# A change to a kernel

A Trainium2 kernel in raw Bass. Each change is traced through the code before it is run; then its result is given, and at the end why.

## The inputs

From the reference program:

~~~python
D_MODEL = 1024
BATCH = 1
SEQ = 256
DEPTH = 2
N_EVEN = (DEPTH + 1) // 2
N_ODD = DEPTH // 2
N_SUB = 3
RMS_EPS = 1e-6
FFN_RES = 0.5
D_FF = ((8 * D_MODEL // 3 + 127) // 128) * 128
POOL_WINDOWS = (2, 4, 8, 16)
POOL_GROUPS = len(POOL_WINDOWS)
POOL_DIM = D_MODEL // 2
POOL_GROUP_DIM = POOL_DIM // POOL_GROUPS
D_SSM = D_MODEL
SSD_HEADDIM = 64
SSD_HEADS = D_SSM // SSD_HEADDIM
SSD_GROUPS = 2
D_STATE = 128
CONV_K = 4
CONV_DIM = D_SSM + 2 * SSD_GROUPS * D_STATE
SSD_CHUNK = 128
IN_AB = POOL_DIM + D_SSM + CONV_DIM + SSD_HEADS
OUT_AB = POOL_DIM + D_SSM
MLA_HEADS = 16
QK_NOPE = 64
QK_ROPE = 32
V_DIM = 64
Q_LORA = 768
KV_LORA = 256
IN_MLA = Q_LORA + KV_LORA + QK_ROPE
ROPE_THETA = 10000.0
Q_BLOCK = 128
DEPTH_2 = 1
MEM_LEN = 256
HEAD_DIM = 64
N_HEADS = D_MODEL // HEAD_DIM
N_KV_GROUPS = 4
HEADS_PER_GROUP = N_HEADS // N_KV_GROUPS
CMP_BLOCK = 32
CMP_STRIDE = 16
SEL_BLOCK = 64
SEL_TOP_N = 16
WINDOW = 512
SEL_Q_CHUNK = 16
CONV_CH = D_MODEL
CONV_WIDTH = 31
def setup_inputs(seed=0):
    out = dict(first_inputs(seed))
    for name, value in second_inputs(seed + 1).items():
        if name != "x":
            out[name + "_2"] = value
    return out
def setup_inputs(seed=0):
    import zlib
    import numpy as np
    out = dict(_drawn_inputs(seed))
    spreads = {}
    factors = {'pool_scale': 6.117,
     'ssd_conv_b': 7.591,
     'ssd_d': 8.0,
     'ssd_norm_g': 4.305,
     'mla_q_norm_g': 8.0,
     'mla_kv_norm_g': 8.0,
     'norm_mix_g_2': 6.385,
     'conv_dw_b_2': 11.392,
     'conv_ln_g_2': 23.351,
     'conv_ln_b_2': 21.917,
     'cmp_pos_2': 3.568,
     'norm_x_g_2': 168.146,
     'norm_ffn_g_2': 11.502,
     'final_norm_g_2': 22.836}
    for name, (base, spread) in spreads.items():
        noise = np.random.default_rng([zlib.crc32(name.encode()), seed]).standard_normal(out[name].shape)
        drawn = base * np.exp(spread * noise) if base else spread * noise
        out[name] = __import__('jax').numpy.asarray(drawn.astype(out[name].dtype))
    for name, factor in factors.items():
        out[name] = (out[name] * factor).astype(out[name].dtype)
    return out
~~~

## The kernel

This version passes the check below. Parts that the changes do not touch are left out, as marked.

~~~python
from contextlib import ExitStack
import math
import numpy as np
import concourse.bass as bass
from concourse import mybir
F32 = mybir.dt.float32
F32R = mybir.dt.float32r
I32 = mybir.dt.int32
ALU = mybir.AluOpType
ACT = mybir.ActivationFunctionType
AX = mybir.AxisListType.X
P = 128
# ... lines 13 to 49 left out
def build(nc, a):
    n_stream = N_BLOCKS
    ctx = ExitStack()
    with ctx:
# ... lines 54 to 60 left out
            def up(self, by=1):
                self.n += by
                return by
# ... lines 64 to 66 left out
        x = sb("resid", [P, QT, D])
        t_both = sb("t_both", [P, 2, 12, L], F32R)
        t_hi, t_lo = t_both[:, 0, :, :], t_both[:, 1, :, :]
        tmp = sb("tmp", [P, 2, 512])
# ... lines 71 to 91 left out
        gate_dram = nc.dram_tensor("gate_scratch", [6, D], F32, kind="Internal").ap()
        u_dram = nc.dram_tensor("u_scratch", [HEADS, P, 384], F32, kind="Internal").ap()
        def col(name, i=0, n=1):
            return cols[:, COL[name][0] + i:COL[name][0] + i + n]
        def cs(name, lo=0, hi=None, rows=P):
            s, e = CST[name]
            return cst[0:rows, s + lo:(e if hi is None else s + hi)]
        def sm(name, lo=0, hi=None, rows=slice(0, P)):
            s, e = SML[name]
            return small[rows, s + lo:(e if hi is None else s + hi)]
# ... lines 102 to 111 left out
        V, A, T, G = Count("vector_steps"), Count("scalar_steps"), Count("tensor_steps"), Count("pool_steps")
# ... lines 113 to 128 left out
        block = ctx.enter_context(nc.Block())
        E, VE, TE, GE = nc.scalar, nc.vector, nc.tensor, nc.gpsimd
# ... lines 131 to 150 left out
            def _(act):
                split_hi(act, h)
# ... lines 153 to 156 left out
                def _(dve):
                    split_lo(dve, h)
# ... lines 159 to 161 left out
        def pay_lo():
            while lo_owed:
                h = lo_owed.pop(0)
                @block.vector
                def _(dve):
                    split_lo(dve, h)
# ... lines 168 to 221 left out
        def _(pool):
# ... lines 223 to 230 left out
            GE.memset(relx[32:33, :], NEG).then_inc(G.sem, G.up())
            pool.wait_ge(G.sem, G.n)
            GE.memset(st[:, 60:62], -0.5).then_inc(G.sem, G.up())
            pool.wait_ge(first_in.sem, first_in.n)
            lanes = [cs("ident", 32 * g, 32 * g + 32).unsqueeze(1).to_broadcast([P, 4, 32]) for g in range(4)]
            GE.tensor_tensor(same_lane[:, :, :], lanes[0], lanes[1], ALU.add).then_inc(G.sem, G.up())
            for g in (2, 3):
                pool.wait_ge(G.sem, G.n)
                GE.tensor_tensor(same_lane[:, :, :], same_lane[:, :, :], lanes[g], ALU.add).then_inc(G.sem, G.up())
# ... lines 240 to 243 left out
        modp_first = [modp, tmp[:, 0, :], tmp[:, 1, :], act_s[:, 0, :]]
# ... lines 245 to 311 left out
        def mod_place(pool, c, turns):
# ... lines 313 to 317 left out
            GE.tensor_tensor(modc[:, sl], mod_sum[:, :], cols[:, bl], ALU.add).then_inc(mod_added, 1)
# ... lines 319 to 357 left out
        def normalize(src, dst, src_ready, landed_first=None, scale_after=0):
            pooled = {}
            halves = (slice(0, 512), slice(512, 1024))
            for q in range(QT):
                @block.scalar
                def _(act):
                    act.wait_ge(A.sem, A.n)
                    if landed_first is not None:
                        act.wait_ge(landed_first.sem, landed_first.n)
                    for f, fs in enumerate(halves):
                        act.wait_ge(V.sem, src_ready[q, f])
                        E.activation(dst(q)[:, fs], src(q)[:, fs], ACT.Square, scale=1.0 / 32,
                                       accum_out=st[:, 2 * q + f:2 * q + f + 1]).then_inc(A.sem, A.up())
                @block.gpsimd
                def _(pool):
                    pool.wait_ge(A.sem, A.n)
                    GE.tensor_scalar(st[:, 8 + q:9 + q], st[:, 2 * q:2 * q + 1], st[:, 2 * q + 1:2 * q + 2], EPS,
                                       ALU.add, ALU.add).then_inc(G.sem, G.up())
                    pool.wait_ge(G.sem, G.n)
                    GE.tensor_tensor(st[:, 16 + q:17 + q], st[:, 8 + q:9 + q], st[:, 60:61], ALU.pow).then_inc(G.sem, G.up())
                pooled[q] = G.n
            @block.vector
            def _(dve):
# ... lines 381 to 387 left out
                for q in range(QT):
                    dve.wait_ge(G.sem, pooled[q])
                    for f, fs in enumerate(halves):
                        VE.tensor_scalar(dst(q)[:, fs], src(q)[:, fs], st[:, 16 + q:17 + q], None, ALU.mult).then_inc(V.sem, V.up())
# ... lines 392 to 395 left out
        def _(act):
            for h in range(2):
                split_hi(act, h)
            for half in range(2):
                mod_load(act, half, 3)
# ... lines 401 to 404 left out
        def _(act):
            split_hi(act, 2)
        @block.vector
        def _(dve):
            for c in range(2, PRE):
                mod_products(dve, c, range(KT), first=True)
            split_lo(dve, 2)
# ... lines 412 to 423 left out
        def _(dve):
            dve.wait_ge(mod_cols, PRE)
            VE.tensor_tensor(modc[:, 0:4 * PRE], ps[7][:, :].rearrange("p (a b) -> p a b", b=32)[:, :, 0], col("mod_b", 0, 4 * PRE), ALU.add).then_inc(mod_added, PRE)
        @block.scalar
        def _(act):
            for half in range(2):
                mod_load(act, half, PRE, extra=8 * PRE)
        rstd_diag = ar(XN - 256, QT, P)
        junk = ar(XN, 2 * QT, 512)
        turns_at = {PRE + FG - 1: PRE, PRE + FG: PRE + 1, PRE + 2 * FG: PRE + 2}
        def squares(src, ready, late_mod=None):
            pooled, rooted, diag_at = {}, {}, {}
            start = A.n
            def square(q, f):
# ... lines 438 to 444 stand in the diff
                                   accum_out=st[:, 2 * q + f:2 * q + f + 1]).then_inc(A.sem, A.up())
                pooled[q] = A.n
            def root(q):
                @block.gpsimd
                def _(pool):
                    pool.wait_ge(A.sem, pooled[q])
                    GE.tensor_scalar(st[:, 8 + q:9 + q], st[:, 2 * q:2 * q + 1], st[:, 2 * q + 1:2 * q + 2], EPS,
                                       ALU.add, ALU.add).then_inc(G.sem, G.up())
                    pool.wait_ge(G.sem, G.n)
                    GE.tensor_tensor(st[:, 16 + q:17 + q], st[:, 8 + q:9 + q], st[:, 60:61], ALU.pow).then_inc(G.sem, G.up())
# ... lines 455 to 460 left out
            def _(act):
                act.wait_ge(G.sem, rooted[0])
                E.activation(rstd_diag[:, 0, :], ident, ACT.Copy, scale=st[:, 16:17]).then_inc(A.sem, A.up())
            diag_at[0] = (ready[0, 1], A.n)
            square(1, 1)
            root(1)
            if late_mod is not None:
                @block.vector
                def _(dve):
                    mod_products(dve, late_mod, (6, 7), turns_at[late_mod])
            @block.vector
            def _(dve):
                dve.wait_ge(G.sem, rooted[1])
# ... lines 474 to 480 stand in the diff
                 columns=None, late_mod=None, late_load=False, busy=0,
                 after_squares=None):
            src_ready = ready or {(q, f): V.n for q in range(QT) for f in range(2)}
            by_tokens = bool(segs) and segs[0] == (0, D) and not done
            entry = (V.n, A.n)
            if by_tokens:
                added = dict(src_ready)
                diag_at = squares(src, src_ready, late_mod)
                if after_squares is not None:
# ... lines 490 to 493 left out
            elif segs:
# ... lines 495 to 512 left out
                def _(pool):
                    pool.wait_ge(V.sem, V.n)
                    GE.tensor_tensor(st[:, 16:16 + 2 * n], st[:, 8:8 + 2 * n],
                                       st[:, 60:61].to_broadcast([P, 2 * n]), ALU.pow).then_inc(G.sem, G.up())
# ... lines 517 to 526 left out
            def pair_slot(kt):
                return (tmp if kt < 4 else act_s)[:, (kt // 2) % 2, :]
# ... lines 529 to 539 left out
            def transpose_tile(kt, qs):
                @block.tensor
                def _(pe):
# ... lines 543 to 545 left out
                    if after_squares is not None and in_bank_of[kt] == 5 and qs[0] == 0:
                        pe.wait_ge(A.sem, kept_before)
                    if late_mod is not None and kt == 5 and qs[0] == 1:
# ... lines 549 to 573 left out
            def empty_tile(kt):
                bank, slot = in_bank(kt), pair_slot(kt)[:, (kt % 2) * L:(kt % 2 + 1) * L]
                if kt % 2 == 0:
                    @block.vector
                    def _(dve):
                        dve.wait_ge(T.sem, turned_at[kt])
                        dve.wait_ge(A.sem, entry[1])
                        if columns is not None and kt == 0:
# ... lines 582 to 584 left out
                        if scale is None:
                            VE.tensor_copy(slot, bank).then_inc(V.sem, V.up())
                        elif shift is None:
# ... lines 588 to 591 left out
                else:
                    @block.scalar
                    def _(act):
                        act.wait_ge(T.sem, turned_at[kt])
                        act.wait_ge(V.sem, entry[0])
                        if columns is not None and kt == 1:
                            act.wait_ge(V.sem, columns_at)
                        if scale is None:
                            E.activation(slot, bank, ACT.Copy).then_inc(A.sem, A.up())
                        elif shift is None:
# ... lines 602 to 609 left out
                def _(act):
                    act.wait_ge(V.sem, emptied[kt])
                    act.wait_ge(A.sem, emptied[kt + 1])
                    E.activation(hi2, src2, ACT.Copy).then_inc(A.sem, A.up())
# ... lines 614 to 619 left out
                def _(dve):
                    dve.wait_ge(A.sem, hi_step[kt])
                    VE.tensor_tensor(lo2, src2, hi2.bitcast(F32), ALU.subtract).then_inc(V.sem, V.up())
                kt_ready[kt0 + kt] = kt_ready[kt0 + kt + 1] = (V.n, hi_step[kt])
            if by_tokens:
                for kt in range(n_kt):
                    transpose_tile(kt, (0,))
                if late_mod is not None:
                    @block.tensor
                    def _(pe):
                        pe.wait_ge(V.sem, added[QT - 1, 1])
                        mod_turn(pe, late_mod, place=L)
                    @block.vector
                    def _(dve):
                        mod_add(dve, late_mod, turns_at[late_mod], place=L)
                    if late_load:
                        mod_first(late_mod + 1, place_free=True, halves=(1,))
            if columns is not None:
# ... lines 638 to 657 left out
            def _(dve):
                dve.wait_ge(A.sem, A.n)
                VE.tensor_tensor(t_lo[:, kt:kt + n, :].rearrange("p a b -> p (a b)"), src,
                                   t_hi[:, kt:kt + n, :].rearrange("p a b -> p (a b)").bitcast(F32), ALU.subtract).then_inc(V.sem, V.up())
# ... lines 662 to 664 left out
        def gate_row(kind):
# ... lines 666 to 669 left out
            def _(pool):
                pool.wait_ge(mod_added, min(N_MOD, kind[0] // 4 + 2))
                pool.wait_ge(V.sem, V.n)
                GE.tensor_scalar(gcol[:, :], modc[:, kind[0]:kind[0] + 8], float(kind[1]), None, ALU.mult).then_inc(G.sem, G.up())
# ... lines 674 to 682 left out
        def rows_product(n_kt, width, kt0=0, kind=None, put_off=False, chained=False, tile_of=None):
# ... lines 684 to 693 left out
            for group in groups:
# ... lines 695 to 728 left out
                else:
                    for _ in group:
                        next_split(lo_later=kind is not None and group[0] == n_blk - 3)
# ... lines 732 to 734 left out
        def narrow_product(n, bank, ahead=0):
# ... lines 736 to 763 left out
            def _(act):
# ... lines 765 to 767 left out
                E.activation(tmp[0:n, 0, 0:L], bank[0:n, 0:L], ACT.Copy).then_inc(A.sem, A.up())
# ... lines 769 to 781 left out
        def narrow_turn(n, bank):
            @block.tensor
            def _(pe):
                keep_busy(bank, 3)
                pe.wait_ge(A.sem, A.n)
                for q in range(QT):
                    last = TE.transpose(bank[:, q * n:(q + 1) * n], tmp[0:n, 0, q * P:(q + 1) * P], ident[0:n, 0:n])
                last.then_inc(T.sem, T.up())
        def columns_product(n_tiles, evac, chained=False, shift=0, tile_of=None, early_tiles=0, after=None):
            fresh = turned["at"] == (V.n, A.n)
            tile = tile_of or (lambda k: k)
            for pair in range(n_tiles // 2):
                which = (pair + shift) % 2
                bank = ps[4 + which]
                for half in range(2):
# ... lines 797 to 829 left out
                    if half == 0:
                        next_split()
                        if after is not None:
# ... lines 833 to 837 left out
                if after is not None:
# ... lines 839 to 848 left out
        def ffn(call, n_mod, mod0, residual, next_mod=None):
# ... lines 850 to 860 left out
            def pe_body(pe, i, first, last_body, owes):
# ... lines 862 to 874 left out
                for t in range(2):
                    for which in range(2):
# ... lines 877 to 897 left out
                        if owes is not None and j == 1:
                            mod_gather(pe, owes, turns)
                if last_body:
                    for q in range(QT):
                        qs = slice(q * P, (q + 1) * P)
                        for f, t in ((0, 0), (1, 0), (0, 1), (1, 1)) if q == 0 else ((0, 0), (0, 1), (1, 0), (1, 1)):
# ... lines 904 to 907 left out
                            fs = slice(f * 512, (f + 1) * 512)
                            last = triple(ps[2 * q + f][:, :], g_hi[:, t, qs], g_lo[:, t, qs],
                                          w_hi[:, slot(j), fs], w_lo[:, slot(j), fs], False, False, t == 1)
# ... lines 911 to 916 left out
                for t in range(2):
# ... lines 918 to 920 left out
                    for q in range(QT):
                        qs = slice(q * P, (q + 1) * P)
                        for f in range(2):
                            fs = slice(f * 512, (f + 1) * 512)
                            last = triple(ps[2 * q + f][:, :], g_hi[:, t, qs], g_lo[:, t, qs],
                                          w_hi[:, slot(j), fs], w_lo[:, slot(j), fs], False,
# ... lines 927 to 950 left out
            def act_body(act, i, static, mod, more, owes):
                for t in range(2):
                    if wide and not (static and i == 0):
                        act.wait_ge(used, h0 + 2 * t + 1 + RING * i)
                        E.activation(tmp[:, t, 0:L], ps[4 + t][:, L:2 * L], ACT.Copy).then_inc(low_kept, 1)
# ... lines 956 to 959 left out
                        E.activation(tmp[:, t, L:2 * L], ps[6 + t][:, L:2 * L], ACT.Copy).then_inc(low_kept, 1)
# ... lines 961 to 965 left out
                    if owes is not None and t == 1:
# ... lines 967 to 972 left out
                    if mod is not None and more:
# ... lines 974 to 977 left out
            def wide_dve_body(dve, i, static):
                for t in range(2):
# ... lines 980 to 982 left out
                    VE.tensor_tensor(act_s[:, t, 0:L], ga[:, 0:L], tmp[:, t, 0:L], ALU.add).then_inc(gate_summed, 1)
# ... lines 984 to 986 left out
                    VE.tensor_tensor(act_s[:, t, L:2 * L], gb[:, 0:L], tmp[:, t, L:2 * L], ALU.add).then_inc(up_summed, 1)
# ... lines 988 to 993 left out
                    if t == 1 and static and i == FG - 1 and residual is not None:
# ... lines 995 to 1000 left out
            def dve_body(dve, i, static, mod):
# ... lines 1002 to 1005 left out
                for t in range(2):
                    if mod is not None and not opening and t == 0:
# ... lines 1008 to 1010 left out
                    if mod is not None and t == 0 and not opening:
# ... lines 1012 to 1015 left out
                    if mod is not None and not opening:
# ... lines 1017 to 1022 left out
                    if mod is not None and opening:
                        mod_products(dve, mod, range(4 * t, 4 * t + 4), turns)
                    if mod is not None and t == 1 and not opening:
                        mod_products(dve, mod, range(5, 6 if static and i == FG - 1 else 8), turns)
                    if t == 1 and static and i == FG - 1 and residual is not None:
# ... lines 1028 to 1033 left out
                if mod is not None and not (late and late_mod):
# ... lines 1035 to 1039 left out
            def emit(lo, hi, mod_of):
# ... lines 1041 to 1053 left out
                def _(act):
# ... lines 1055 to 1057 left out
                    else:
                        m = mod_of(lo)
                        act_body(act, lo, True, m, m is not None and lo + 1 < n_mod, owed_of(lo) if owing else None)
# ... lines 1061 to 1079 left out
            if n_mod:
                blocks["hi"] = h0 + RING
                emit(0, 1, with_mod)
                if n_mod == FG:
                    emit(1, FG - 2, with_mod)
                    if residual is not None:
# ... lines 1086 to 1088 left out
                else:
                    emit(1, n_mod - 1, with_mod)
                    if residual is not None:
# ... lines 1092 to 1094 left out
            else:
                emit(0, 1, no_mod)
                emit(1, FG - 1, no_mod)
                if residual is not None:
# ... lines 1099 to 1103 left out
            if next_mod is not None:
# ... lines 1105 to 1107 left out
        def add_residual(kind):
            for q in range(QT):
                for f in range(2):
                    @block.vector
                    def _(dve):
                        if (q, f) == (QT - 1, 1):
                            dve.wait_ge(used, blocks["pe"])
                        else:
                            dve.wait_ge(T.sem, acc_step[q, f])
                        if (q, f) == (0, 0):
                            dve.wait_ge(A.sem, A.n)
                        product = (tmp if q == 0 else act_s)
                        fs = slice(f * 512, (f + 1) * 512)
                        if kind is not None:
                            if (q, f) == (0, 0):
# ... lines 1123 to 1133 stand in the diff
                sh, sc = mods
                before = A.n
                def gain_and_scale():
                    @block.vector
                    def _(dve):
                        dve.wait_ge(T.sem, T.n)
                        dve.wait_ge(used, blocks["pe"])
                        dve.wait_ge(A.sem, before)
                        dve.wait_ge(mod_added, (max(sh, sc) + 8) // 4)
# ... lines 1143 to 1145 left out
                turn(lambda q: x[:, q, :], KT, [(0, D)], lambda k: sg[:, k:k + 1], lambda k: modc[:, sh + k:sh + k + 1],
                     dst=lambda q: ar(XN, QT, D)[:, q, :], ready=ready or dict(x_ready), done=ready is not None,
                     mods_before=mods_before, early=early, columns=gain_and_scale, late_mod=late_mod, late_load=late_load, busy=busy)
            else:
                turn(lambda q: x[:, q, :], KT, [(0, D)], lambda k: gain(k, 1), None,
                     dst=lambda q: ar(XN, QT, D)[:, q, :], ready=dict(x_ready), early=early, busy=busy, after_squares=after_squares)
# ... lines 1152 to 1154 left out
        norm_x(lambda k, n: col("norm_g", k, n), (mod_at(0, 0), mod_at(0, 1)), ready=first_norm, mods_before=PRE)
# ... lines 1156 to 1161 left out
        up = ar(6180, 4, 272)
# ... lines 1163 to 1174 left out
        def _(pool):
            pool.wait_ge(T.sem, T.n)
            pool.wait_ge(used, blocks["pe"])
            GE.memset(xb[:, :, 0:3], 0.0).then_inc(G.sem, G.up())
            GE.memset(up[:, :, 0:16], 0.0).then_inc(G.sem, G.up())
# ... lines 1180 to 1197 left out
            def _(act):
                act.wait_ge(V.sem, V.n)
                E.activation(dte, dtu, ACT.Exp).then_inc(A.sem, A.up())
                E.activation(alog, rowv[:, 16:32], ACT.Exp).then_inc(A.sem, A.up())
            @block.vector
            def _(dve):
                dve.wait_ge(A.sem, A.n)
                VE.tensor_scalar(dtu, dte, 1.0, None, ALU.add).then_inc(V.sem, V.up())
            @block.scalar
            def _(act):
                act.wait_ge(V.sem, V.n)
                E.activation(dtv, dtu, ACT.Ln).then_inc(A.sem, A.up())
# ... lines 1210 to 1259 left out
            def _(act):
                act.wait_ge(V.sem, tapped[pair])
                E.activation(xc[:, 2 * pair:2 * pair + 2, :], xc[:, 2 * pair:2 * pair + 2, :], ACT.Silu).then_inc(A.sem, A.up())
# ... lines 1263 to 1300 left out
            def _(act):
                act.wait_ge(V.sem, small_at["sums"])
                E.activation(dend, dend, ACT.Exp).then_inc(A.sem, A.up())
# ... lines 1304 to 1314 left out
            def _(act):
                act.wait_ge(T.sem, at)
                E.activation(btok[:, :, :].rearrange("p a b -> p (a b)"), ps[6][:, 0:2 * P], ACT.Copy).then_inc(A.sem, A.up())
# ... lines 1318 to 1325 left out
        cbt = tmp[:, 0, :]
# ... lines 1327 to 1343 left out
            def _(dve):
                dve.wait_ge(T.sem, at - 1)
                dve.wait_ge(A.sem, narrow_at)
                VE.tensor_copy(cbt, ps[7][:, :]).then_inc(V.sem, V.up())
            small_at["cb"] = V.n
            @block.scalar
            def _(act):
                act.wait_ge(T.sem, at)
                for g in range(2):
                    E.activation(state[:, g * 512:(g + 1) * 512], ps[2 + g][:, :], ACT.Copy).then_inc(A.sem, A.up())
# ... lines 1354 to 1356 left out
        for pair in range(8):
# ... lines 1358 to 1378 left out
            if pair == 0:
                @block.tensor
                def _(pe):
                    pe.wait_ge(A.sem, narrow_at)
                    for q in range(QT):
                        last = TE.transpose(ps[7][:, q * 16:(q + 1) * 16], tmp[0:16, 0, q * P:(q + 1) * P], ident[0:16, 0:16])
# ... lines 1385 to 1399 left out
        def _(act):
            act.dma_start(u_dram, u_keep[:, :].unsqueeze(1)
                          .to_broadcast([HEADS, P, 384])).then_inc(scratch.sem, scratch.up(16))
# ... lines 1403 to 1406 left out
        def _(pool):
            pool.wait_ge(A.sem, copied[7])
            for step in range(7):
                pool.wait_ge(G.sem, G.n)
                for g, win in enumerate(windows):
# ... lines 1412 to 1414 left out
                    if step < 4 and w_ < win:
                        cur = up[:, g, :] if step == 0 else win_buf[g][1 - step % 2]
                        GE.tensor_tensor(win_buf[g][step % 2][:, 2 * w_:272], cur[:, 2 * w_:272],
                                         cur[:, w_:272 - w_], ALU.add).then_inc(G.sem, G.up())
                    elif step == 4:
                        GE.tensor_scalar(out[:, 16:272], total[:, 16:272], 1.0 / win, None, ALU.mult).then_inc(G.sem, G.up())
                    elif step == 5:
                        GE.tensor_tensor(out[:, 16:32], total[:, 16:32], cs("recip", 16 * g, 16 * g + 16), ALU.mult).then_inc(G.sem, G.up())
                    elif step == 6:
                        GE.tensor_tensor(out[:, 16:272], out[:, 16:272], up[:, g, 16:272], ALU.subtract).then_inc(G.sem, G.up())
# ... lines 1425 to 1449 left out
        def z_keep():
            while z_todo:
                h, pair, half = z_todo.pop(0)
                if half == 1:
                    @block.scalar
                    def _(act):
                        act.wait_ge(used, h + 1)
                        E.activation(zT[:, 2 * pair:2 * pair + 2, :].rearrange("p a b -> p (a b)"), ps[pair % 2][:, :],
                                     ACT.Silu).then_inc(A.sem, A.up())
# ... lines 1459 to 1561 left out
            def _(act):
                act.wait_ge(V.sem, gated_at[quad])
                E.activation(zT[:, two, :], xc[:, two, :], ACT.Square).then_inc(A.sem, A.up())
# ... lines 1565 to 1617 left out
        def group_sums():
# ... lines 1619 to 1631 left out
            def _(dve):
                dve.wait_ge(T.sem, at)
                VE.tensor_scalar(wide, ps[7][:, :].rearrange("p (a b) -> p a b", b=P)[:, :, 0], 1.0 / 512, EPS, ALU.mult,
                                 ALU.add).then_inc(V.sem, V.up())
            at = V.n
            @block.gpsimd
            def _(pool):
                pool.wait_ge(V.sem, at)
                GE.tensor_tensor(root, wide, st[:, 60:61].to_broadcast([P, 4]), ALU.pow).then_inc(G.sem, G.up())
# ... lines 1641 to 1663 left out
                def _(act):
                    act.wait_ge(used, z_at)
                    act.wait_ge(V.sem, scaled_at)
                    E.activation(t_hi[:, two, :], xc[:, two, :], ACT.Copy).then_inc(A.sem, A.up())
# ... lines 1668 to 1671 left out
                def _(dve):
                    dve.wait_ge(A.sem, y_hi[quad])
                    VE.tensor_tensor(t_lo[:, two, :], xc[:, two, :], t_hi[:, two, :].bitcast(F32), ALU.subtract).then_inc(V.sem, V.up())
# ... lines 1675 to 1686 left out
                def _(dve):
                    mod_products(dve, PRE + FG, range(2 * between[0] - 14, 2 * between[0] - 12), turns_at[PRE + FG])
        turned["at"] = (V.n, A.n)
        meanwhile.append(beside)
        rows_product(12, D, kind=(mod_at(0, 5), 1.0), put_off=True, tile_of=lambda k: 8 + k if k < 4 else k - 4)
# ... lines 1692 to 1746 left out
        def _(act):
            act.wait_ge(V.sem, angles_at)
            E.activation(sinr, ang, ACT.Sin).then_inc(A.sem, A.up())
            E.activation(cosr, rnd, ACT.Sin).then_inc(A.sem, A.up())
# ... lines 1751 to 1782 left out
            def _(act):
                act.wait_ge(used, done)
                E.activation(squared[:, i, :], ps[4 + i][:, :], ACT.Square).then_inc(A.sem, A.up())
# ... lines 1786 to 1800 left out
        def root_of(mean, root):
            at = V.n
            @block.gpsimd
            def _(pool):
                pool.wait_ge(V.sem, at)
                GE.tensor_tensor(root, mean, st[:, 60:61].to_broadcast([P, 2]), ALU.pow).then_inc(G.sem, G.up())
# ... lines 1807 to 1817 left out
            def _(act):
                act.wait_ge(T.sem, at)
                E.activation(rows, bank, ACT.Copy).then_inc(A.sem, A.up())
# ... lines 1821 to 1832 left out
            def _(act):
                act.wait_ge(V.sem, scaled)
                act.wait_ge(used, tiles_used[0] if i else done)
                E.activation(t_hi[:, slot:slot + 2, :].rearrange("p a b -> p (a b)"), latent[:, i, :], ACT.Copy).then_inc(A.sem, A.up())
# ... lines 1837 to 1851 left out
        def _(pe):
            pe.wait_ge(A.sem, narrow_at)
            for q in range(QT):
                last = TE.transpose(ps[3][:, q * 32:(q + 1) * 32], tmp[0:32, 0, q * P:(q + 1) * P], ident[0:32, 0:32])
# ... lines 1856 to 1859 left out
        def _(dve):
            dve.wait_ge(T.sem, kv_sums)
            VE.tensor_scalar(kv_mean, sums_of(ps[1], 0), 1.0 / 256, EPS, ALU.mult, ALU.add).then_inc(V.sem, V.up())
# ... lines 1863 to 1886 left out
        def _(pe):
            pe.wait_ge(V.sem, kt_ready[8][0])
        early_sums = token_sums((1, 2), ps[4], 0)
        @block.vector
        def _(dve):
            dve.wait_ge(T.sem, early_sums)
            VE.tensor_scalar(q_early, sums_of(ps[4], 0), 1.0 / 768, EPS, ALU.mult, ALU.add).then_inc(V.sem, V.up())
# ... lines 1894 to 1898 left out
        def kv_unit(part, q, f, last_unit):
            h = blocks["pe"]
            qs, fs = slice(q * P, (q + 1) * P), slice(f * 512, (f + 1) * 512)
            @block.tensor
            def _(pe):
# ... lines 1904 to 1910 left out
                for k in range(2):
                    s = (h + k) % RING
                    last = triple(ps[2 * q + f][:, :], t_hi[:, 8 + k, qs], t_lo[:, 8 + k, qs], w_hi[:, s, fs], w_lo[:, s, fs],
# ... lines 1914 to 1966 left out
            def _(dve):
                dve.wait_ge(A.sem, kept)
                q3 = qm[:, q, :].rearrange("p (h d) -> p h d", d=96)
                rope(dve, q3[:, lo:hi, 64:96], q, hi - lo, q3[:, lo:hi, 64:80], q3[:, lo:hi, 80:96])
# ... lines 1971 to 2032 left out
            def _(act):
                act.wait_ge(T.sem, prepped[h])
                E.activation(qk[0:96, h % 2, :], ps[4][0:96, :], ACT.Copy).then_inc(A.sem, A.up())
# ... lines 2036 to 2079 left out
        def turn_weights(h):
# ... lines 2081 to 2090 left out
            def _(act):
                act.wait_ge(T.sem, turned_p[h])
                E.activation(tmp[:, h % 2, 0:384], ps[6][:, 0:384], ACT.Copy).then_inc(A.sem, A.up())
            copied_p[h] = A.n
        def pair_values(j):
            slot = mixed_slot[j]
            @block.tensor
            def _(pe):
# ... lines 2099 to 2101 left out
                for kt, (of, n) in enumerate(((0, L), (2 * P, P))):
                    for odd in range(2):
                        h = 2 * j + odd
                        last = TE.matmul(ps[7][64 * odd:64 * odd + 64, L - n:L], vm[:, kt, h * 64:(h + 1) * 64], tmp[:, odd, of:of + n],
# ... lines 2106 to 2110 left out
            def _(act):
                act.wait_ge(T.sem, valued[j])
                act.wait_ge(used, done)
                E.activation(t_hi[:, slot, :], ps[7][:, 0:L], ACT.Copy).then_inc(A.sem, A.up())
            hi_at = A.n
            @block.vector
            def _(dve):
                dve.wait_ge(A.sem, hi_at)
                VE.tensor_tensor(t_lo[:, slot, :], ps[7][:, 0:L], t_hi[:, slot, :].bitcast(F32), ALU.subtract).then_inc(V.sem, V.up())
            mixed[j] = V.n
            kt_ready[slot] = (V.n, hi_at)
        def out_unit(k, q, parts=(0, 1)):
# ... lines 2123 to 2125 left out
            def _(pe):
# ... lines 2127 to 2132 left out
                for f in parts:
                    fs = slice(f * 512, (f + 1) * 512)
                    last = triple(ps[2 * q + f][:, :], t_hi[:, slot, qs], t_lo[:, slot, qs], w_hi[:, s, fs], w_lo[:, s, fs],
# ... lines 2136 to 2180 left out
                pool.wait_ge(A.sem, A.n)
                pool.wait_ge(T.sem, T.n)
                pool.wait_ge(used, blocks["pe"])
                pool.dma_start(dst, a[gain][0:1, :].to_broadcast([P, D])).then_inc(later.sem, later.up(16))
        load_gain(first_gain, "g_first")
        ffn(3, 0, 0, (mod_at(1, 8), 0.5))
        def norm_rows(row):
            for q in range(QT):
                @block.scalar
                def _(act):
                    for f in range(2):
                        fs = slice(f * 512, (f + 1) * 512)
                        act.wait_ge(V.sem, x_ready[q, f])
                        E.activation(ar(XN, QT, D)[:, q, fs], x[:, q, fs], ACT.Square, scale=1.0 / 32,
                                       accum_out=st[:, 2 * q + f:2 * q + f + 1]).then_inc(A.sem, A.up())
                @block.gpsimd
                def _(pool):
                    pool.wait_ge(A.sem, A.n)
                    GE.tensor_scalar(st[:, 8 + q:9 + q], st[:, 2 * q:2 * q + 1], st[:, 2 * q + 1:2 * q + 2], EPS,
                                       ALU.add, ALU.add).then_inc(G.sem, G.up())
                    pool.wait_ge(G.sem, G.n)
                    GE.tensor_tensor(st[:, 16 + q:17 + q], st[:, 8 + q:9 + q], st[:, 60:61], ALU.pow).then_inc(G.sem, G.up())
                @block.vector
                def _(dve):
                    dve.wait_ge(G.sem, G.n)
                    dve.wait_ge(later.sem, later.n)
                    for f in range(2):
                        fs = slice(f * 512, (f + 1) * 512)
                        VE.scalar_tensor_tensor(out=x[:, q, fs], in0=x[:, q, fs], scalar=st[:, 16 + q:17 + q],
                                                  in1=row[:, fs], op0=ALU.mult, op1=ALU.mult).then_inc(V.sem, V.up())
                        x_ready[q, f] = V.n
# ... lines 2212 to 2214 left out
        def _(pe):
            pe.wait_ge(small_in.sem, small_in.n)
            for kind in range(2):
                for lp in range(16):
                    w = sm("w1", (kind * 16 + lp) * 64, (kind * 16 + lp + 1) * 64)
                    last = TE.matmul(ps[5][0:64, 64 * kind:64 * kind + 60], w,
                                     sm("pos", kind * 16 + lp - 59, kind * 16 + lp + 1), start=lp == 0, stop=lp == 15)
# ... lines 2222 to 2225 left out
            def _(act):
                act.wait_ge(T.sem, position_at)
                E.activation(position_sum, ps[5][0:64, 0:128].rearrange("p (k c) -> p k c", c=64)[:, :, 59],
                             ACT.Copy).then_inc(A.sem, A.up())
# ... lines 2230 to 2250 left out
        def _(pool):
# ... lines 2252 to 2254 left out
            GE.memset(cin[:, :, 0:30], 0.0).then_inc(G.sem, G.up())
            GE.memset(grow[:, :], 0.0).then_inc(G.sem, G.up())
# ... lines 2257 to 2261 left out
        def next_taps():
            if pending and 2 * pending[0][0] + 1 in cin_step:
                taps(*pending.pop(0))
# ... lines 2265 to 2278 left out
            def _(dve):
                dve.wait_ge(A.sem, A.n)
                VE.tensor_tensor(cin[:, pair, 30:286], bank[:, 0:L], s, ALU.mult).then_inc(V.sem, V.up())
# ... lines 2282 to 2285 left out
                def _(act):
                    act.wait_ge(T.sem, T.n)
                    act.wait_ge(used, blocks["pe"])
                    E.activation(gates[:, :, :].rearrange("p a b -> p (a b)"), ps[7][:, 0:96], ACT.Sigmoid).then_inc(A.sem, A.up())
# ... lines 2290 to 2308 left out
        def _(pool):
            pool.wait_ge(V.sem, V.n)
            pool.wait_ge(A.sem, A.n)
            GE.memset(act_s[:, :, :], 0.0).then_inc(G.sem, G.up())
# ... lines 2313 to 2352 left out
        for kind in range(2):
            src, zk = cmp_in[kind], zc_of[kind]
            @block.tensor
            def _(pe):
                pe.wait_ge(A.sem, cmp_in_at)
                for lp in range(16):
                    w = sm("w1", (kind * 16 + lp) * 64, (kind * 16 + lp + 1) * 64)
                    last = TE.matmul(cmp_z[kind][0:64, 0:60], w, src[:, :, 2 * lp:2 * lp + 16 * (N_CMP - 1) + 1:16],
                                     start=lp == 0, stop=lp == 15)
                last.then_inc(T.sem, T.up())
            cmp_mm[kind] = T.n
            @block.scalar
            def _(act):
                act.wait_ge(T.sem, cmp_mm[kind])
                act.wait_ge(A.sem, position_kept[0])
                E.activation(zk[0:64, 0:60], cmp_z[kind][0:64, 0:60], ACT.Silu,
                             bias=st[0:64, 62 + kind:63 + kind]).then_inc(A.sem, A.up())
            silu_at[kind] = A.n
# ... lines 2371 to 2378 left out
        for which in range(2):
# ... lines 2380 to 2385 left out
        def _(pe):
            for kind in range(2):
                zk = zc_of[kind]
                pe.wait_ge(A.sem, silu_at[kind])
                w = sm("w2", kind * 64, kind * 64 + 64, rows=slice(0, 64))
                if kind == 0:
# ... lines 2392 to 2438 left out
        def fill_keep():
            while fill_todo:
                h, part, pair, half = fill_todo.pop(0)
# ... lines 2442 to 2446 left out
                    def _(act):
                        act.wait_ge(used, h + 1)
                        E.activation(dst[:, 2 * (pair % 4):2 * (pair % 4) + 2, :].rearrange("p a b -> p (a b)"),
                                       ps[pair % 2][:, :], ACT.Copy).then_inc(A.sem, A.up())
# ... lines 2451 to 2454 left out
                def _(act):
                    split_hi(act, ahead)
                lo_todo.append(ahead)
        lo_todo = []
        def fill_lo():
            while lo_todo:
                ahead = lo_todo.pop(0)
                @block.vector
                def _(dve):
                    split_lo(dve, ahead)
        @block.tensor
        def _(pe):
            keep_busy(ps[6], 7)
            pe.wait_ge(A.sem, kcmp_at[0])
# ... lines 2469 to 2504 left out
        def _(act):
            act.wait_ge(V.sem, V.n)
            E.activation(pn, pn, ACT.Exp).then_inc(A.sem, A.up())
# ... lines 2508 to 2620 left out
        def pass_turn(n):
# ... lines 2622 to 2632 left out
            def _(act):
                act.wait_ge(T.sem, turned_n[n])
                E.activation(tmp[:, n % 2, 0:3 * P], ps[4 + n % 2][:, 0:3 * P], ACT.Copy).then_inc(A.sem, A.up())
            pt_kept[n] = A.n
        def pair_values(n):
# ... lines 2638 to 2640 left out
            def _(pe):
# ... lines 2642 to 2646 left out
                for kt in (1, 0):
                    for m in (n, n + 1):
                        _, h, br = head_of(m)
                        rows = slice(64 * (h % 2), 64 * (h % 2) + 64)
                        last = TE.matmul(bank[rows, kt * P:L], vd[br][:, kt, (h // 4) * 64:(h // 4 + 1) * 64],
                                         tmp[:, m % 2, kt * L:kt * P + L], start=False, stop=br == 1 and kt == 0,
# ... lines 2653 to 2657 left out
            def _(act):
                act.wait_ge(T.sem, pv_done[4 * pr + 3])
                E.activation(qT[:, pr, :], ps[6 + pr % 2][:, 0:L], ACT.Copy).then_inc(A.sem, A.up())
# ... lines 2661 to 2664 left out
        def channel_sums(src, bank, ready):
            @block.tensor
            def _(pe):
                pe.wait_ge(V.sem, ready[0])
                pe.wait_ge(A.sem, ready[1])
# ... lines 2670 to 2677 left out
            def _(dve):
                dve.wait_ge(T.sem, sums_done[0])
                VE.tensor_scalar(mean, sum_bank(0)[:, 0:L], 1.0 / D, None, ALU.mult).then_inc(V.sem, V.up())
# ... lines 2681 to 2691 left out
            def _(act):
                act.wait_ge(V.sem, at)
                E.activation(by_pair(square, pr), by_pair(cv, pr), ACT.Square).then_inc(A.sem, A.up())
            squares_at[0] = A.n
        squares_at = [0]
        def deviation_sums():
# ... lines 2698 to 2708 left out
            def _(dve):
                dve.wait_ge(T.sem, at)
                VE.tensor_scalar(wide, sum_bank(1)[:, 0:QT * P].rearrange("p (a b) -> p a b", b=P)[:, :, 0], 1.0 / D, EPS, ALU.mult, ALU.add).then_inc(V.sem, V.up())
# ... lines 2712 to 2714 left out
            def _(pool):
                pool.wait_ge(V.sem, at)
                GE.tensor_tensor(root, wide, st[:, 60:62], ALU.pow).then_inc(G.sem, G.up())
# ... lines 2718 to 2732 left out
            def _(dve):
                dve.wait_ge(T.sem, at)
                VE.tensor_copy(rstd, bank[:, L:2 * L]).then_inc(V.sem, V.up())
# ... lines 2736 to 2738 left out
            def _(dve):
                dve.wait_ge(V.sem, sum_read[7])
                VE.tensor_tensor(by_pair(cv, pr), by_pair(cv, pr), rstd.unsqueeze(1).to_broadcast([P, 2, L]),
                                   ALU.mult).then_inc(V.sem, V.up())
# ... lines 2743 to 2754 left out
            def _(act):
                act.wait_ge(V.sem, rescaled[pr])
                for k in (2 * pr, 2 * pr + 1):
                    E.activation(cv[:, k, :], cv[:, k, :], ACT.Silu, scale=col("ln_g", k), bias=col("ln_b", k)).then_inc(A.sem, A.up())
# ... lines 2759 to 2787 left out
            def _(act):
                act.wait_ge(A.sem, exp_done[N_PASS - 1])
                E.activation(st[:, 20:21], st[:, 20:21], ACT.Silu).then_inc(A.sem, A.up())
# ... lines 2791 to 2822 left out
        for v in (gattn, gconv):
            for pr in range(4):
                @block.scalar
                def _(act):
                    E.activation(by_pair(v, pr), by_pair(v, pr), ACT.Sigmoid).then_inc(A.sem, A.up())
                if v is gattn:
                    @block.vector
                    def _(dve):
                        dve.wait_ge(A.sem, A.n)
                        VE.tensor_tensor(by_pair(gattn, pr), by_pair(gattn, pr), by_pair(qT, pr), ALU.mult).then_inc(V.sem, V.up())
# ... lines 2833 to 2876 left out
                def _(dve):
                    dve.wait_ge(A.sem, y_hi[pr])
                    VE.tensor_tensor(t_lo[:, to, :], gattn[:, two, :], t_hi[:, to, :].bitcast(F32), ALU.subtract).then_inc(V.sem, V.up())
# ... lines 2880 to 2909 left out
        def _(pe):
            pe.wait_ge(later.sem, later.n)
# ... lines 2912 to 2914 left out
        x_diag = squares(lambda q: x[:, q, :], dict(x_ready))
# ... lines 2916 to 2918 left out
        pair_buffer = (tmp[:, 0, :], tmp[:, 1, :], act_s[:, 0, :], act_s[:, 1, :])
# ... lines 2920 to 2944 left out
                    def _(dve):
                        dve.wait_ge(T.sem, tile_in[first])
                        dve.wait_ge(A.sem, entry[1])
                        VE.tensor_scalar(slot, x_bank(kt), col("nx", kt), None, ALU.mult).then_inc(V.sem, V.up())
# ... lines 2949 to 2951 left out
                    def _(act):
                        act.wait_ge(T.sem, tile_in[first])
                        act.wait_ge(V.sem, entry[0])
                        E.activation(slot, x_bank(kt), ACT.Copy, scale=col("nx", kt)).then_inc(A.sem, A.up())
# ... lines 2956 to 2969 left out
                def _(dve):
                    dve.wait_ge(A.sem, hi_of[kt])
                    VE.tensor_tensor(t_lo[:, two, :].rearrange("p a b -> p (a b)"), pair_buffer[kt // 2],
                                     t_hi[:, two, :].rearrange("p a b -> p (a b)").bitcast(F32), ALU.subtract).then_inc(V.sem, V.up())
# ... lines 2974 to 3034 left out
        def x_weights(h):
# ... lines 3036 to 3047 left out
            def _(act):
                act.wait_ge(T.sem, x_turned[h])
                E.activation(tmp[:, h % 2, :], ps[7][:, :], ACT.Copy).then_inc(A.sem, A.up())
            x_copied[h] = A.n
        def x_values(h):
            bank, slot = value_bank[h], x_slot(2 * h)
            @block.tensor
            def _(pe):
                pe.wait_ge(A.sem, max(x_copied[h], vx_at))
                for d in range(2):
                    for kt in range(QT):
                        last = TE.matmul(bank[:, d * L:(d + 1) * L], vx[:, kt, h * L + d * P:h * L + (d + 1) * P],
                                         tmp[:, h % 2, kt * L:(kt + 1) * L], start=kt == 0, stop=kt == QT - 1)
# ... lines 3061 to 3071 left out
            def _(dve):
                dve.wait_ge(A.sem, hi_at)
                VE.tensor_tensor(t_lo[:, two, :].rearrange("p a b -> p (a b)"), bank[:, :],
                                 t_hi[:, two, :].rearrange("p a b -> p (a b)").bitcast(F32), ALU.subtract).then_inc(V.sem, V.up())
# ... lines 3076 to 3089 left out
        def x_out(ks):
# ... lines 3091 to 3093 left out
            def _(pe):
                for q in range(QT):
# ... lines 3096 to 3099 left out
                    for f in range(2):
                        fs = slice(f * 512, (f + 1) * 512)
                        for i, k in enumerate(ks):
# ... lines 3103 to 3107 left out
                            last = triple(ps[2 * q + f][:, :], t_hi[:, slot, qs], t_lo[:, slot, qs], w_hi[:, s, fs], w_lo[:, s, fs],
# ... lines 3109 to 3136 left out
        def _(sp):
            for q in range(QT):
                for f in range(2):
                    fs = slice(f * 512, (f + 1) * 512)
                    sp.wait_ge(V.sem, x_ready[q, f])
                    sp.dma_start(a["out"][q * P:(q + 1) * P, fs], x[:, q, fs]).then_inc(stored.sem, stored.up(16))
# ... lines 3143 to 3239 left out
def kernel(**inputs):
# ... lines 3241 to 3253 left out
    aps = {n[3:]: nc.dram_tensor(n, v.shape, mybir.dt.from_np(v.dtype), kind="ExternalInput").ap()
           for n, v in arrays.items()}
    aps["out"] = nc.dram_tensor("out_0", (L, D), F32, kind="ExternalOutput").ap()
# ... lines 3257 to 3259 left out
~~~

## The check

Each version is built for the chip and then run in the instruction-level simulator with its race detector on. The run must end, and the outputs must be finite and agree with the reference within bounds. A version can fail by a data race, a semaphore race, a deadlock, NaN or inf, wrong values, a read of memory that it has not written, or a refusal by the build. The simulator fills memory that was never written with NaN and refuses most reads of bytes that still belong to an earlier tile. The race detector takes semaphore waits and drains, with what follows from them, as order. Queue order serves between TensorE's matmuls and transposes, except in the row-tile case below; on another engine it does not order a compute instruction's write after an earlier compute instruction's read, whatever the distance. It also counts as data races, when nothing orders them, two engines on one PSUM bank and 32-partition quadrant, reads included; two matmuls from different row tiles of one tiling mode into one bank and quadrant; and two Pool instructions in which different Q7 cores both read or both write the same 16 partitions, the cores being counted from each operand's start partition. A wait on an engine's compute instruction covers its earlier compute instructions. Most reads of SBUF or PSUM bytes last written under another tensor's name are refused, padding included.

## Change 1, to the kernel above

~~~diff
--- before.py
+++ after.py
@@ -438,7 +438,10 @@
                 fs = slice(f * 512, (f + 1) * 512)
                 @block.scalar
                 def _(act):
-                    act.wait_ge(V.sem, ready[q, f])
+                    if (q, f) in pool_added:
+                        act.wait_ge(G.sem, pool_added.pop((q, f)))
+                    else:
+                        act.wait_ge(V.sem, ready[q, f])
                     if (q, f) == (0, 0):
                         act.wait_ge(A.sem, start)
                     E.activation(junk[:, 2 * q + f, :], src(q)[:, fs], ACT.Square, scale=1.0 / 32,
@@ -474,7 +477,7 @@
                 VE.tensor_scalar(rstd_diag[:, 1, :], ident, st[:, 17:18], None, ALU.mult).then_inc(V.sem, V.up())
             diag_at[1] = (V.n, A.n)
             return diag_at
-        x_ready = {}
+        x_ready, pool_added = {}, {}
         kt_ready = {}
         turned = {"at": (0, 0)}
         def turn(src, n_kt, segs=None, scale=None, shift=None, kt0=0, dst=None, ready=None, done=False, mods_before=0, early=4,
@@ -1123,11 +1126,23 @@
                                 dve.wait_ge(row_landed, 16 * rows_made[0])
                             VE.tensor_tensor(product[:, f, :], ps[2 * q + f][:, :], grow[:, fs],
                                                ALU.mult).then_inc(V.sem, V.up())
-                            dve.wait_ge(V.sem, V.n)
-                            VE.tensor_tensor(x[:, q, fs], x[:, q, fs], product[:, f, :], ALU.add).then_inc(V.sem, V.up())
+                            if q == 1:
+                                dve.wait_ge(V.sem, V.n)
+                                if f == 1:
+                                    dve.wait_ge(G.sem, pool_added[0, 1])
+                                VE.tensor_tensor(x[:, q, fs], x[:, q, fs], product[:, f, :], ALU.add).then_inc(V.sem, V.up())
                         else:
                             VE.tensor_tensor(x[:, q, fs], x[:, q, fs], ps[2 * q + f][:, :], ALU.add).then_inc(V.sem, V.up())
                         x_ready[q, f] = V.n
+                    if kind is not None and q == 0:
+                        @block.gpsimd
+                        def _(pool):
+                            fs = slice(f * 512, (f + 1) * 512)
+                            pool.wait_ge(V.sem, x_ready[0, f])
+                            GE.tensor_tensor(x[:, 0, fs], x[:, 0, fs], tmp[:, f, :], ALU.add).then_inc(G.sem, G.up())
+                        pool_added[0, f] = G.n
+            if kind is not None:
+                x_ready[0, 0] = x_ready[0, 1] = x_ready[1, 1]
         def norm_x(gain, mods=None, ready=None, mods_before=0, early=4, late_mod=None, late_load=False, busy=0,
                    after_squares=None):
             if mods is not None:
~~~

### Trace

1. The hunks, in order.
 - `square(q, f)` in `squares`: the Activation wait becomes `G.sem >= pool_added.pop((q, f))` when the key is present, otherwise `V.sem >= ready[q, f]`.
 - `x_ready, pool_added = {}, {}`: a new dictionary shared by the whole build.
 - `add_residual`: the q = 0 add into `x[:, 0, fs]` leaves VectorE. q = 1 keeps its add, and at f = 1 it first waits for `pool_added[0, 1]`.
 - `add_residual`: a new Pool block does `x[:, 0, fs] += tmp[:, f, :]` and records `G.n`.
 - After the loops, `x_ready[0, 0] = x_ready[0, 1] = x_ready[1, 1]`.

2. Is the new Pool instruction legal? `x` and `tmp` are SBUF tensors, both F32, with [P, 512] slices. No PSUM operand appears; the Trainium skill's PSUM page forbids PSUM to Pool. `product` at q = 0 is `tmp`, so `product[:, f, :]` is exactly `tmp[:, f, :]`. All operands start at partition 0, so each Q7 core keeps its own 16 partitions, and the two Pool adds touch disjoint columns. Legal.

3. Does the Pool add have its inputs? Let V.n = v on entry, with `kind` set.
 - (0,0): the multiply makes v+1, so `x_ready[0, 0]` = v+1. Pool waits V >= v+1, then adds; G becomes g+1 and `pool_added[0, 0]` = g+1.
 - (0,1): the multiply makes v+2. Pool waits v+2; `pool_added[0, 1]` = g+2.
 - (1,0): the multiply makes v+3, a wait, and the add makes v+4.
 - (1,1): the multiply makes v+5, waits on V >= v+5 and G >= g+2, and the add makes v+6.
 The blocks are traced as they are declared, since `x_ready[q, f] = V.n` already depended on that. `pool_added[0, 1]` therefore exists when (1,1) reads it.

4. Are earlier readers of `x[:, 0, :]` ordered before the Pool write? The (0,0) DVE block waits `A.sem >= A.n`, and T for the products. Pool waits on a V step after those waits, so it inherits them. Closed by `pool.wait_ge(V.sem, x_ready[0, f])`.

5. Can a later writer overtake the Pool read of `tmp`? In `turn`, `entry = (V.n, A.n)` has V.n >= v+6, and the scalar `empty_tile` waits on `entry[0]`. Step v+6 follows G >= g+2, which covers both Pool adds. The DVE side writes its slot behind T steps; the (1,1) add on its own queue also carries a G wait before them. The same v+6 covers `diag_at[0] = (ready[0, 1], A.n)`, because `ready[0, 1]` is now v+6. Closed.

6. Does the direct consumer work? When `norm_x` follows at once, `squares(src, src_ready, late_mod)` reaches square(0,0), which pops g+1 and waits G >= g+1. square(0,1) pops g+2. q = 1 has no key and waits on V. The Pool add needs only VectorE, whose waits concern earlier work, and `root` puts its Pool block after the adds. No cycle is visible here.

7. Is the key always consumed by the `squares` that belongs to that residual? Only `pop` inside `square` removes it. `norm_rows` is another reader of `x`: it waits `act.wait_ge(V.sem, x_ready[q, f])` and never pops. Its data is right, as `x_ready[0, f]` = v+6 follows the Pool adds, but the keys survive.

8. Where does `norm_rows` run? `ffn(3, 0, 0, (mod_at(1, 8), 0.5))` has a residual kind, and `norm_rows` is defined next, with `first_gain` loaded for it just before. The calls of `add_residual` inside `ffn` and of `norm_rows(...)` are among lines left out. The printed code still points to `ffn(3)` ending in `add_residual` with a kind, because `residual` is that parameter. So (0,0) → g+1 and (0,1) → g+2 remain after it.

9. What does `norm_rows` write? For q = 0, f = 0, VectorE does `VE.scalar_tensor_tensor(out=x[:, q, fs], in0=x[:, q, fs], ...)` at step w+1, then `x_ready[0, 0]` = w+1. f = 1 gives w+2; q = 1 gives w+3 and w+4. Each waits for `G.n` of its own root, which is beyond g+2.

10. What reads `x` next through `squares`? The second part normalizes the same `x`. The `mods is None` branch of `norm_x` passes `segs = [(0, D)]` with `done` false, so `by_tokens` is true and `squares` runs with `ready=dict(x_ready)`. At square(0,0) the key is still present, so the wait is G >= g+1, the old residual add. The wait on V >= w+1 is not emitted. square(0,1) likewise waits on g+2 instead of w+2.

11. Does another wait order that read after step w+1? square(0,0) also waits `A.sem >= start`, with `start = A.n`. The last A steps known are the `norm_rows` squares, which precede w+1. The `position_sum` copy waits for T at `position_at`; its matmuls wait on `small_in`, with no V wait in the printed lines. The G value g+1 is older than the root that w+1 waits for. None of these implies V >= w+1. Lines 2230 to 2250 are left out and could hold an Activation wait on V, but none is shown.

12. Consequence: ScalarE reads `x[:, 0, 0:512]` for its squares while VectorE writes the same bytes, with no order between them. The Trainium skill's overview says engines run in parallel and synchronize only through semaphores. The first engine pair concerned is Activation read against Vector write, on SBUF. If timing let the old values through, the mean square would be of un-normalized rows, which is a wrong value too, but the detector sees the access pair first.

13. Other places: the later `x_diag = squares(lambda q: x[:, q, :], dict(x_ready))` finds the keys already popped, provided its residuals have no kind, and falls back to V. G is incremented by Pool alone, so no semaphore race arises.

14. Weighing: the moved add itself is well ordered. The fault is the leftover key after `norm_rows`, which replaces the needed V wait by one long satisfied. It depends on unprinted calls that the surrounding code strongly implies. The forecast is a data race on `x[:, 0, :]` between the `norm_rows` write on VectorE and the next Square on ScalarE.

Verdict before the run: it fails with a data race (chance of passing: 12 in 100).

### Result

The version failed with a data race.

~~~text
RaceCondition: Single-core race (core 0)
READ(resid) without proper synchronization with prior op WRITE(resid) which is DVE instruction #1327, but this READ is only synchronized with DVE instructions through #1326.
Prior Instruction I-10544 : DVE TensorScalarPtr wait:S[rows_landed]>=16 out=[dt.float32@resid_set:[[2048, 128], [1, 512]]] in=[dt.float32@resid_set:[[2048, 128], [1, 512]], dt.float32@st_set+16:[[64, 128], [1, 1]], dt.float32@arena_set:[[16464, 128], [1, 512]]] op0=AluOpType.mult reverse0=False op1=AluOpType.mult reverse1=False apply_transpose=False is_tensor_scalar_addr=False is_scalar_tensor_tensor=True is_tensor_tensor_scan=False negate_second_output=False  update:S[vector_steps]++1
Current Instruction I-10603 : ACT Activation wait:S[scalar_steps]>=253 out=[dt.float32@arena_set+14416:[[16464, 128], [1, 512]], dt.float32@st_set:[[64, 128], [1, 1]]] in=[dt.float32@resid_set:[[2048, 128], [1, 512]], 0, 0.03125, 0] func=ActivationFunctionType.Square  update:S[scalar_steps]++1
~~~

## Trying a fix

Step 10 found this fault: VectorE #1327, I-10544, is the `norm_rows` write of `resid`, and I-10603 the later Square, ordered only through #1326. A repair must drop the surviving key where `norm_rows` renews `x_ready[q, f]`; waiting on V everywhere would undo the early squares.

~~~diff
--- before.py
+++ after.py
@@ -2225,4 +2225,5 @@
                                                   in1=row[:, fs], op0=ALU.mult, op1=ALU.mult).then_inc(V.sem, V.up())
                         x_ready[q, f] = V.n
+                        pool_added.pop((q, f), None)
         norm_rows(first_gain)
         position_sum = st[0:64, 62:64]
~~~

After `norm_rows`, `squares` finds no key for q = 0 and waits for `V.sem >= ready[q, f]`, which counts the row write. Direct residual-to-`squares` paths still pop their Pool counts. The default `None` covers q = 1 and any call without keys. No semaphore count or buffer changes. The remaining risk is an unprinted reader or writer of `x` or `tmp` that relied on the old order; the printed consumers are covered, so passing is likely. Chance of passing: 87 in 100.

The patched version passed the check.

The run confirms that dropping the key where `norm_rows` renews `x_ready` restores the order; the patched version was not run on a chip. It cures the fault without an added wait. Where the residual is followed directly by `squares`, the wait on the Pool counts stays. The patch takes nothing from `norm_rows`, which never used the table: change 1 itself made its q = 0 squares wait for the step of the last residual add, by setting `x_ready[0, f]` to `x_ready[1, 1]`. The word "must" in the try is too strict: it is enough that the key is gone before the next `squares`, and the Square of `norm_rows` could also have popped it for its own wait.

## Why change 1 failed

The rule, from the message and the check's text, is that a read on another engine must be ordered after the write by semaphore waits or drains, or by what follows from them. In the unchanged kernel `act.wait_ge(V.sem, ready[q, f])` gave that order.

The Trainium skill's overview page calls unsynced concurrent access to the same memory a real hazard, so a chip could read the rows before or during scaling; this was not run there.

The trace in hindsight. The forecast was right. Steps 7 to 10 decided it.

Step 11 left open whether lines left out ordered the pair; the message settles that they do not. Its printed wait on `scalar_steps` agrees with the wait on `start` that step 11 names.

Step 8 rested on calls of `add_residual` and `norm_rows` that the kernel's listing leaves out. The patch's diff prints the latter, `norm_rows(first_gain)`, and the write in the message, scaled by a column of `st` and a row in the arena, agrees with it. The passing of the patched version, which only drops keys inside `norm_rows`, fits the former.

One detail of step 11 is wrong: only the q = 0 squares of `norm_rows` precede w+1. Those of q = 1 are declared after it and wait on `x_ready[1, f]`, which does not cover it, so the step's conclusion stands.

To carry over. When a build-time table of pending steps redirects a wait and is cleared only by one consumer, check every other reader and writer of that buffer: an entry that outlives a later write can replace the wait on that write with an older one that does not cover it.
